# A change to a kernel

A Trainium2 kernel in raw Bass for eight cores. Each change is traced through the code before it is run; then its result is given, and at the end why.

## The inputs

From the reference program:

~~~python
D_MODEL = 1024
BATCH = 8
SEQ = 2048
DEPTH = 1
Q_BLOCK = 128
POOL_WIDTH = D_MODEL // 2
POOL_WINDOWS = (2, 4, 8, 16)
N_POOL_GROUPS = len(POOL_WINDOWS)
POOL_GROUP = POOL_WIDTH // N_POOL_GROUPS
SB_HEAD_DIM = 64
SB_HEADS = (D_MODEL // 2) // SB_HEAD_DIM
SB_WIDTH = SB_HEADS * SB_HEAD_DIM
IN_WIDTH = POOL_WIDTH + 3 * SB_WIDTH
N_BRANCHES = 2
D_FF = 4 * D_MODEL
RMS_EPS = 1e-6
def setup_inputs(seed: int = 0) -> dict:
    key = jax.random.key(seed)
    ks = jax.random.split(key, 20)
    f32 = jnp.float32
    nrm = lambda k, shape, fan_in: jax.random.normal(k, shape, f32) * (fan_in ** -0.5)
    gain = lambda k, n: 1.0 + 0.02 * jax.random.normal(k, (n,), f32)
    return {
        "x": jax.random.normal(ks[0], (BATCH, SEQ, D_MODEL), f32),
        "g_pre_mix": gain(ks[1], D_MODEL),
        "w_in": nrm(ks[2], (D_MODEL, IN_WIDTH), D_MODEL),
        "w_pool_mix": nrm(ks[3], (N_POOL_GROUPS, POOL_GROUP, POOL_GROUP), POOL_GROUP),
        "pool_scale": gain(ks[4], POOL_WIDTH),
        "w_br_pool": nrm(ks[5], (POOL_WIDTH, D_MODEL), POOL_WIDTH),
        "w_br_sb": nrm(ks[6], (SB_WIDTH, D_MODEL), SB_WIDTH),
        "w_gate": nrm(ks[7], (D_MODEL, N_BRANCHES * D_MODEL), D_MODEL),
        "b_gate": 0.01 * jax.random.normal(ks[8], (N_BRANCHES * D_MODEL,), f32),
        "w_out": nrm(ks[9], (D_MODEL, D_MODEL), D_MODEL),
        "g_post_mix": gain(ks[10], D_MODEL),
        "g_pre_mlp": gain(ks[11], D_MODEL),
        "w_up": nrm(ks[12], (D_MODEL, D_FF), D_MODEL),
        "w_down": nrm(ks[13], (D_FF, D_MODEL), D_FF),
        "g_post_mlp": gain(ks[14], D_MODEL),
    }
~~~

## The kernel

This version passes the check below.

~~~python
import numpy as np
import ml_dtypes
from collections import Counter
from contextlib import ExitStack
import concourse.bass as bass
import concourse.mybir as mybir
from concourse.bass_utils import run_bass_kernel_spmd
F32 = mybir.dt.float32
BF16 = mybir.dt.bfloat16
I32 = mybir.dt.int32
AF = mybir.ActivationFunctionType
ALU = mybir.AluOpType
S = 2048
D = 1024
NT = S // 128
NP = 4
EPS = 1e-6
MAGIC = 1597463007.0
WIN = (2, 4, 8, 16)
NB = 3
UNITS = []
def _add(kind, p, n, j=0):
    for i in range(n):
        UNITS.append((kind, p, i, j))
for _p in range(2):
    for _kind in ("T1", "Q", "K", "V"):
        _add(_kind, _p, 4)
for _p in range(2):
    _add("U", _p, 4)
for _p in range(NP):
    for _dc in range(9):
        if _dc < 8:
            UNITS.append(("GA", _p, _dc, 0))
            UNITS.append(("GB", _p, _dc, 0))
        if _p == 0 and _dc in (1, 2):
            _add("PM", _dc - 1, 4)
        if _dc:
            UNITS.append(("BP", _p, _dc - 1, 0))
            UNITS.append(("BS", _p, _dc - 1, 0))
    if _p + 2 < NP:
        _add("T1", _p + 2, 4)
    for _t in range(4):
        _add("O", _p, 2, _t)
    if _p + 2 < NP:
        for _kind in "UQKV":
            _add(_kind, _p + 2, 4)
    _add("T2", _p, 4)
    if _p + 2 < NP:
        _add("PM", _p + 2, 4)
    _add("UP", _p, 32)
    for _half in range(2):
        for _pair in range(2):
            for _j in range(4):
                UNITS.append(("DN", _p, 2 * _pair, 4 * _half + _j))
                UNITS.append(("DN", _p, 2 * _pair + 1, 4 * _half + _j))
AT_U = {u: n for n, u in enumerate(UNITS)}
COST = {"T1": 1.5, "T2": 1.5, "PM": 1, "BP": 4, "BS": 4}
BANK = {}
DONE = {}
ACTS = {}
VECS = {}
RELS = {}
FREED = []
_nd = _na = _nv = _nr = 0
for _u in UNITS:
    _kind, _p, _i, _j = _u
    _first, _last = (_j % 4 == 0, _j % 4 == 3) if _kind == "DN" else (True, True)
    if _first:
        BANK[_u] = len(FREED)
        FREED.append(None)
    else:
        BANK[_u] = BANK[(_kind, _p, _i, _j - 1)]
    if _last:
        _nd += 1
        if _kind in ("BP", "BS", "UP", "O") or (_kind == "DN" and _j == 7):
            _nv += 1
            FREED[BANK[_u]] = ("v", _nv)
        else:
            _na += 1
            FREED[BANK[_u]] = ("a", _na)
        if _kind == "UP":
            _nr += 1
    DONE[_u], ACTS[_u], VECS[_u], RELS[_u] = _nd, _na, _nv, _nr
CHUNKS = []
CHUNK_OF = {}
def _chunk(key, units):
    for u in units:
        CHUNK_OF[u] = len(CHUNKS)
    CHUNKS.append((key, units[-1]))
for _c, _kind in enumerate("QKVU"):
    _chunk(("win", (1, 2, 3, 0)[_c]), [(_kind, p, i, 0) for p in range(2) for i in range(4)])
for _p in range(NP):
    for _dc in range(8):
        _chunk(("g", _dc), [(k, _p, _dc, 0) for k in ("GA", "GB", "BP", "BS")])
    for _dh in range(2):
        _chunk(("o", _dh), [("O", _p, _dh, t) for t in range(4)])
    if _p + 2 < NP:
        for _c, _kind in enumerate("UQKV"):
            _chunk(("win", _c), [(_kind, _p + 2, i, 0) for i in range(4)])
    for _f in range(8):
        _chunk(("up", _f), [("UP", _p, 4 * _f + i, 0) for i in range(4)])
    for _half in range(2):
        for _j in range(4):
            _chunk(("dn", 4 * _half + _j), [("DN", _p, t, 4 * _half + _j) for t in range(4)])
USE = []
_uses = Counter()
for _key, _u in CHUNKS:
    _uses[_key] += 1
    USE.append(_uses[_key])
COPIES = list(_uses)
OPENS = {}
for _u in UNITS:
    if _u in CHUNK_OF:
        OPENS.setdefault(CHUNK_OF[_u], _u)
def store_use(key):
    return 1 if key[0] in ("win", "o") or key[1] % 2 == 0 else 2
def is_cast(m):
    return USE[m] <= store_use(CHUNKS[m][0])
def is_stored(m):
    return USE[m] == store_use(CHUNKS[m][0])
def casts(m):
    return sum(1 for i in range(m % 4, m + 1, 4) if is_cast(i))
STEPS = []
for _p in range(NP):
    for _hp in range(4):
        for _q in range(4):
            for _c in range(_p, -1, -1):
                STEPS.append(dict(p=_p, hp=_hp, q=_q, c=_c, diag=_c == _p, c0=128 * _q if _c == _p else 0,
                                  first=_q == 0 and _c == _p, last=_q == 3 and _c == 0, grp=4 * _p + _hp))
NST = len(STEPS)
NSLOT = NST + 4
END_OF = [max(n for n, t in enumerate(STEPS) if t["p"] == p) for p in range(NP)]
def _slots():
    out = [0] * len(UNITS)
    n = 0
    for lo, hi, first, last in ((("V", 0, 0, 0), ("GB", 0, 1, 0), 0, 21), (("GA", 0, 2, 0), ("DN", 2, 3, 6), 21, NSLOT)):
        a, b = AT_U[lo], AT_U[hi]
        w = [0.3 + (512 - STEPS[k]["c0"]) / 512 if k < NST else 0.5 for k in range(first, last)]
        total, share = sum(COST.get(UNITS[u][0], 8) for u in range(a, b + 1)), sum(w)
        done = got = 0.0
        for u in range(a, b + 1):
            done += COST.get(UNITS[u][0], 8)
            while n < last and (got + w[n - first]) / share <= done / total + 1e-9:
                got += w[n - first]
                n += 1
            out[u] = n
    for u in range(1, len(UNITS)):
        out[u] = max(out[u], out[u - 1])
    return out
SLOTS = _slots()
for _p in range(NP):
    assert SLOTS[AT_U[("BS", _p, 0, 0)] - 1] >= END_OF[_p] + 5, (_p, SLOTS[AT_U[("BS", _p, 0, 0)] - 1], END_OF[_p])
    if _p > 1:
        assert SLOTS[AT_U[("V", _p, 3, 0)]] <= END_OF[_p - 1] + 1
POOL_AT = {}
for _p in range(NP):
    for _k in range(12):
        _at = AT_U[("U", _p, 0, 0)] + (4 + _k // 2 + 2 * _p if _p < 2 else 4 + _k)
        POOL_AT.setdefault(_at, []).append((_p, _k // 3, _k % 3))
def build_nc():
    nc = bass.Bass("TRN2", target_bir_lowering=False)
    def dram_in(name, shape, dt=F32):
        return nc.dram_tensor(name, list(shape), dt, kind="ExternalInput").ap()
    x_d = dram_in("x", [S, D])
    w_d = {"win": dram_in("w_in", [4, 128, 4096]), "g": dram_in("w_gb", [8, 128, 3072]), "o": dram_in("w_out", [2, 128, 4096]),
           "up": dram_in("w_up", [8, 128, 4096]), "dn": dram_in("w_down", [8, 128, 4096])}
    wpm_d = dram_in("w_pool_mix", [4, 128, 128])
    gains_d = dram_in("gains", [4, 128, D])
    pscale_d = dram_in("pscale", [128, 4])
    bgate_d = dram_in("bgate", [128, 16])
    invcnt_d = dram_in("invcnt", [128, 64])
    ident_d = dram_in("ident", [128, 128], BF16)
    msk_d = dram_in("msk", [128, 512])
    out_d = nc.dram_tensor("out", [S, D], F32, kind="ExternalOutput").ap()
    wbf_d = nc.dram_tensor("wbf", [len(COPIES), 128, 4096], BF16).ap()
    es = ExitStack()
    with es:
        def sb(name, shape, dt):
            return es.enter_context(nc.sbuf_tensor(name, list(shape), dt))
        def sem(name):
            return es.enter_context(nc.semaphore(name))
        KT_ = sb("KT", [128, 8192], BF16)
        VV_ = sb("VV", [128, 8192], BF16)
        QT_ = sb("QT", [128, 4096], BF16)
        HT_ = sb("HT", [128, 8192], BF16)
        OT_ = sb("OT", [128, 4096], BF16)
        YP_ = sb("YP", [128, 4096], BF16)
        ATB = sb("ATB", [128, 16384], BF16)
        H2_ = sb("H2", [128, 4096], BF16)
        WS = sb("WS", [128, 16384], BF16)
        RR_ = sb("RR", [128, 2052], F32)
        AA_ = sb("AA", [128, 3072], BF16)
        AS_ = sb("AS", [128, 2048], BF16)
        MSK = sb("MSK", [128, 512], F32)
        GN = sb("GN", [128, 4096], F32)
        X1 = sb("X1", [128, 4096], F32)
        HB = sb("HB", [128, 2048], BF16)
        JK = sb("JK", [128, 1024], BF16)
        IDN = sb("IDN", [128, 128], BF16)
        WPM = sb("WPM", [128, 512], BF16)
        PSC = sb("PSC", [128, 4], F32)
        BGT = sb("BGT", [128, 16], F32)
        ICN = sb("ICN", [128, 64], F32)
        UH = sb("UH", [128, 64], F32)
        ST = sb("ST", [128, 192], F32)
        PZ = [es.enter_context(nc.psum_tensor("pz%d" % i, [128, 512], F32)) for i in range(3)]
        PT = es.enter_context(nc.psum_tensor("pt", [128, 1024], BF16))
        PO = es.enter_context(nc.psum_tensor("po", [128, 512], F32))
        PD = [es.enter_context(nc.psum_tensor("pd%d" % i, [128, 512], F32)) for i in range(NB)]
        KT = KT_[:].rearrange("p (c t) -> p c t", c=4)
        VV = VV_[:].rearrange("p (t e) -> p t e", t=16)
        QT = [QT_[:, i * 2048:(i + 1) * 2048].rearrange("p (c t) -> p c t", c=4) for i in range(2)]
        HT = [HT_[:, i * 4096:(i + 1) * 4096].rearrange("p (k t) -> p k t", k=8) for i in range(2)]
        OT = [OT_[:, i * 2048:(i + 1) * 2048].rearrange("p (c t) -> p c t", c=4) for i in range(2)]
        YP = [YP_[:, i * 2048:(i + 1) * 2048].rearrange("p (c t) -> p c t", c=4) for i in range(2)]
        H2 = H2_[:].rearrange("p (k t) -> p k t", k=8)
        AT = ATB[:].rearrange("p (c t) -> p c t", c=32)
        MT = ATB[:, 0:4096].rearrange("p (c t) -> p c t", c=8)
        ATf, H2f, HBf = ATB[:].bitcast(F32), H2_[:].bitcast(F32), HB[:].bitcast(F32)
        RR = [RR_[:, i * 1026:(i + 1) * 1026].rearrange("p (h n) -> p h n", h=2) for i in range(2)]
        AA = [AA_[:, i * 1024:(i + 1) * 1024].rearrange("p (h n) -> p h n", h=2) for i in range(3)]
        AS = [AS_[:, i * 1024:(i + 1) * 1024].rearrange("p (h n) -> p h n", h=2) for i in range(2)]
        PT3 = PT[:].rearrange("p (h n) -> p h n", h=2)
        HBS = [HB[:, 0:1024], HB[:, 1024:2048]]
        HALF = [HBf[:, 0:512], HBf[:, 512:1024]]
        SIG = [[ATf[:, 2048 + (2 * i + b) * 512:2560 + (2 * i + b) * 512] for b in range(2)] for i in range(2)]
        PRD = [[ATf[:, 4096 + (2 * i + b) * 512:4608 + (2 * i + b) * 512] for b in range(2)] for i in range(2)]
        OS = [ATf[:, 2048 + t * 1024:3072 + t * 1024] for t in range(4)]
        FFS = [H2f[:, t * 512:(t + 1) * 512] for t in range(4)]
        G1, G2, G3, G4 = [GN[:, i * 1024:(i + 1) * 1024] for i in range(4)]
        def x1(t):
            return X1[:, t * 1024:(t + 1) * 1024]
        def xs(i):
            if i < 8:
                return ATf[:, i * 1024:(i + 1) * 1024]
            return ATf[:, 6144 + (i % 4) * 1024:7168 + (i % 4) * 1024] if i % 4 < 2 else H2f[:, (i % 4 - 2) * 1024:(i % 4 - 1) * 1024]
        def plt_of(p):
            return ATB[:, 2048:4096] if p == 1 else ATB[:, 0:2048]
        def upool(p, i):
            if p == 1:
                return X1[:, i * 528:(i + 1) * 528]
            return ATf[:, 6144 + i * 528:6672 + i * 528] if i < 3 else H2f[:, (i - 3) * 528:(i - 2) * 528]
        def bank(u):
            return PD[BANK[u] % NB][:]
        def st(base, i, n=1):
            return ST[:, base + i:base + i + n]
        MS1, MSO, MSP, MSX, MSA, MSB, R1, RO, RX, RD, VA, VB, T16 = 0, 16, 32, 48, 64, 80, 96, 112, 128, 144, 160, 164, 168
        def slot(m):
            return WS[:, (m % 4) * 4096:(m % 4) * 4096 + 4096]
        def wblk(u, b, n=128):
            base = (CHUNK_OF[u] % 4) * 4096 + b * 128
            return WS[:, base:base + n]
        s_idn, s_msk, s_icn, s_psc, s_bgt, s_wpm = sem("idn"), sem("msk"), sem("icn"), sem("psc"), sem("bgt"), sem("wpm")
        s_gain = [sem("gain%d" % i) for i in range(4)]
        s_x = [sem("xin%d" % i) for i in range(NT)]
        s_r = [sem("resid%d" % i) for i in range(4)]
        s_w = [sem("wslot%d" % i) for i in range(4)]
        s_v = [sem("wback%d" % i) for i in range(4)]
        s_c = [sem("wcopy%d" % i) for i in range(len(COPIES))]
        s_out = sem("out")
        dmm, da, dv, rel, dnc = sem("dense_mm"), sem("dense_act"), sem("dense_vec"), sem("relu"), sem("down_chunk")
        sq, hb1, hb6, xa, mt_d, plt, vs = (sem("squares"), sem("h"), sem("h2"), sem("x1"), sem("merged"), sem("pooled"),
                                           sem("vec_chain"))
        dfa, dfb, fin = sem("down_a"), sem("down_b"), sem("final")
        qk_d, sg_d, rc_d, sc_d, su_d = sem("qk"), sem("sig"), sem("carry"), sem("scan"), sem("att")
        tr_d, ev_d, av_d, ot_d = sem("att_tr"), sem("att_ev"), sem("av"), sem("ot")
        order = [("x", i) for i in range(8)]
        for p in range(NP):
            order += [("x", 4 * p + 8 + t) for t in range(4) if p + 2 < NP]
            for t in range(4):
                order += [("o", 4 * p + t), ("p", 4 * p + t)]
            order += [("x1", 4 * p + t) for t in range(4)]
            order += [("da", 4 * p + t) for t in range(4)] + [("db", 4 * p + t) for t in range(4)]
        nsq = {k: i + 1 for i, k in enumerate(order)}
        def freed(e, u):
            if BANK[u] >= NB:
                kind, n = FREED[BANK[u] - NB]
                e.wait_ge(da if kind == "a" else dv, n)
        def released(e, m):
            kind, p, i, j = CHUNKS[m][1]
            if kind == "DN" and j % 4 < 3:
                e.wait_ge(dnc, 6 * p + 3 * (j // 4) + j % 4 + 1)
            else:
                e.wait_ge(dmm, DONE[CHUNKS[m][1]])
        def stored(e, m):
            if is_stored(m):
                e.wait_ge(s_c[COPIES.index(CHUNKS[m][0])], 16)
        def landed(e, m):
            n = casts(m)
            if is_cast(m):
                e.wait_ge(s_w[m % 4], 16 * n)
            else:
                e.wait_ge(s_v[m % 4], 16 * (m // 4 + 1 - n))
        def tensor(e):
            def attend(n):
                if n < NST:
                    t = STEPS[n]
                    p, hp, q, c, c0 = t["p"], t["hp"], t["q"], t["c"], t["c0"]
                    if n == 0 or STEPS[n - 1]["p"] != p:
                        e.wait_ge(da, ACTS[("K", p, 3, 0)])
                    if n:
                        e.wait_ge(sc_d, 2 * n - 1)
                    for hd in range(2):
                        rows = slice(64 * hd, 64 * hd + 64)
                        i = e.matmul(PZ[(2 * n + hd) % 3][:, c0:512], QT[p % 2][rows, hp, q * 128:q * 128 + 128],
                                     KT[rows, hp, c * 512 + c0:c * 512 + 512], start=True, stop=True)
                    i.then_inc(qk_d, 1)
                m = n - 2
                if 0 <= m < NST:
                    t = STEPS[m]
                    e.wait_ge(su_d, m + 1)
                    if m:
                        e.wait_ge(ev_d, m)
                    for hd in range(2):
                        for b in range(t["c0"] // 128, 4):
                            i = e.transpose(PT3[:, hd, b * 128:b * 128 + 128], AA[m % 3][:, hd, b * 128:b * 128 + 128], IDN[:])
                    i.then_inc(tr_d, 1)
                m = n - 3
                if 0 <= m < NST:
                    t = STEPS[m]
                    hp, q, c, b0 = t["hp"], t["q"], t["c"], t["c0"] // 128
                    e.wait_ge(ev_d, m + 1)
                    if t["first"] and t["grp"]:
                        e.wait_ge(ot_d, t["grp"])
                    if t["first"] and t["hp"] == 0:
                        e.wait_ge(da, ACTS[("V", t["p"], 3, 0)])
                    for b in range(b0, 4):
                        for hd in range(2):
                            i = e.matmul(PO[64 * hd:64 * hd + 64, q * 128:q * 128 + 128],
                                         VV[:, 4 * c + b, (2 * hp + hd) * 64:(2 * hp + hd) * 64 + 64],
                                         AS[m % 2][:, hd, b * 128:b * 128 + 128], start=t["first"] and b == b0,
                                         stop=c == 0 and b == 3, skip_group_check=True)
                    i.then_inc(av_d, 1)
            e.wait_ge(s_idn, 16)
            for n, u in enumerate(UNITS):
                kind, p, a, j = u
                if kind != "DN" or j % 4 == 0:
                    freed(e, u)
                if u in CHUNK_OF and OPENS[CHUNK_OF[u]] == u:
                    landed(e, CHUNK_OF[u])
                if kind in ("T1", "T2"):
                    e.wait_ge(hb1 if kind == "T1" else hb6, 4 * p + a + 1)
                    for k in range(8):
                        i = e.transpose(bank(u).bitcast(BF16)[:, k * 128:(k + 1) * 128], HBS[a % 2][:, k * 128:(k + 1) * 128], IDN[:])
                elif kind in ("Q", "K", "U"):
                    e.wait_ge(da, ACTS[("T1", p, 3, 0)])
                    for k in range(8):
                        i = e.matmul(bank(u), wblk(u, 4 * k + a), HT[p % 2][:, k, :], start=k == 0, stop=k == 7)
                elif kind == "V":
                    for k in range(8):
                        i = e.matmul(bank(u), HT[p % 2][:, k, a * 128:(a + 1) * 128], wblk(u, 4 * k, 512), start=k == 0, stop=k == 7)
                elif kind == "PM":
                    if p == 0 and a == 0:
                        e.wait_ge(s_wpm, 16)
                    e.wait_ge(plt, 4 * p + a + 1)
                    i = e.matmul(bank(u), WPM[:, a * 128:(a + 1) * 128], plt_of(p)[:, a * 512:(a + 1) * 512], start=True, stop=True)
                elif kind in ("GA", "GB"):
                    for k in range(8):
                        i = e.matmul(bank(u), wblk(u, (0 if kind == "GA" else 8) + k), HT[p % 2][:, k, :], start=k == 0, stop=k == 7)
                elif kind in ("BP", "BS"):
                    src = YP[p % 2] if kind == "BP" else OT[p % 2]
                    if a == 0 and kind == "BP":
                        e.wait_ge(da, ACTS[("PM", p, 3, 0)])
                    elif a == 0:
                        e.wait_ge(ot_d, 4 * p + 4)
                    for k in range(4):
                        i = e.matmul(bank(u), wblk(u, (16 if kind == "BP" else 20) + k), src[:, k, :], start=k == 0, stop=k == 3)
                elif kind == "O":
                    for k in range(8):
                        if a == 0 and j == 0 and k in (0, 6, 7):
                            e.wait_ge(mt_d, 8 * p + max(6, k + 1))
                        i = e.matmul(bank(u), MT[:, k, j * 128:(j + 1) * 128], wblk(u, 4 * k, 512), start=k == 0, stop=k == 7)
                elif kind == "UP":
                    if a == 0:
                        e.wait_ge(da, ACTS[("T2", p, 3, 0)])
                    for k in range(8):
                        i = e.matmul(bank(u), wblk(u, 8 * (a % 4) + k), H2[:, k, :], start=k == 0, stop=k == 7)
                else:
                    if j < 4 and a == 0:
                        e.wait_ge(dv, VECS[("UP", p, 8 * j + 7, 0)])
                    for f in range(8):
                        i = e.matmul(bank(u), AT[:, 8 * (j % 4) + f, a * 128:(a + 1) * 128], wblk(u, 4 * f, 512),
                                     start=j % 4 == 0 and f == 0, stop=j % 4 == 3 and f == 7)
                if kind != "DN" or j % 4 == 3:
                    i.then_inc(dmm, 1)
                elif a == 3:
                    i.then_inc(dnc, 1)
                for k in range(SLOTS[n - 1] if n else 0, SLOTS[n]):
                    attend(k)
        def scalar(e):
            def square(key, src, dst, junk):
                if nsq[key] > 1:
                    e.wait_ge(sq, nsq[key] - 1)
                e.activation(junk, src, AF.Square, scale=0.5, accum_out=dst).then_inc(sq, 1)
            def square_x(i):
                e.wait_ge(s_x[i], 16)
                square(("x", i), xs(i), st(MS1, i), JK[:])
            def square_x1(p, t):
                e.wait_ge(xa, 4 * p + t + 1)
                square(("x1", 4 * p + t), x1(t), st(MSX, 4 * p + t), JK[:])
            def attend(n):
                m = n - 4
                if 0 <= m < NST and STEPS[m]["last"]:
                    e.wait_ge(av_d, m + 1)
                    e.activation(OT[STEPS[m]["p"] % 2][:, STEPS[m]["hp"], :], PO[:], AF.Copy).then_inc(ot_d, 1)
                if n < NST:
                    c0 = STEPS[n]["c0"]
                    e.wait_ge(qk_d, n + 1)
                    for hd in range(2):
                        z = PZ[(2 * n + hd) % 3][:, c0:512]
                        e.activation(z, z, AF.Sigmoid, scale=-1.0).then_inc(sg_d, 1)
                m = n - 2
                if 0 <= m < NST:
                    c0 = STEPS[m]["c0"]
                    e.wait_ge(tr_d, m + 1)
                    if m >= 2:
                        e.wait_ge(av_d, m - 1)
                    e.activation(AS[m % 2][:, :, c0:512], PT3[:, :, c0:512], AF.Copy).then_inc(ev_d, 1)
            square_x(0)
            square_x(1)
            for n, u in enumerate(UNITS):
                kind, p, a, j = u
                if kind == "T1" and p == 0 and a == 0:
                    square_x(2)
                    square_x(3)
                if kind == "Q" and p == 0:
                    square_x(4 + a)
                if kind == "GA" and 2 <= a < 6 and p + 2 < NP:
                    square_x(4 * p + 8 + a - 2)
                b = UNITS[n - 5]
                if b[0] == "O" and b[1] < 2 and b[2] == 1 and b[3] % 2:
                    square_x1(b[1], b[3] - 1)
                    square_x1(b[1], b[3])
                if kind != "DN" or j % 4 == 3:
                    e.wait_ge(dmm, DONE[u])
                if kind in ("T1", "T2"):
                    dst = HT[p % 2] if kind == "T1" else H2
                    if kind == "T2" and a == 0 and p + 2 < NP:
                        e.wait_ge(plt, 4 * p + 12)
                    e.activation(dst[:, :, a * 128:(a + 1) * 128], bank(u).bitcast(BF16).rearrange("p (k t) -> p k t", k=8),
                                 AF.Copy).then_inc(da, 1)
                elif kind == "Q":
                    e.activation(QT[p % 2][:, a, :], bank(u), AF.Copy, scale=0.125).then_inc(da, 1)
                elif kind == "K":
                    e.activation(KT[:, a, p * 512:(p + 1) * 512], bank(u), AF.Copy).then_inc(da, 1)
                elif kind == "V":
                    e.activation(VV[:, 4 * p + a, :], bank(u), AF.Copy).then_inc(da, 1)
                elif kind == "U":
                    if a == 0:
                        e.wait_ge(hb1, 8 if p < 2 else 4 * p + 4)
                    e.activation(upool(p, a)[:, 0:512], bank(u), AF.Copy).then_inc(da, 1)
                elif kind == "PM":
                    e.activation(YP[p % 2][:, a, :], bank(u), AF.Copy, scale=PSC[:, a:a + 1]).then_inc(da, 1)
                elif kind in ("GA", "GB"):
                    b = 0 if kind == "GA" else 1
                    if p == 0 and a == 0 and b == 0:
                        e.wait_ge(s_psc, 16)
                        e.wait_ge(s_bgt, 16)
                    if a >= 2:
                        e.wait_ge(dv, VECS[("BP" if b == 0 else "BS", p, a - 2, 0)])
                    e.activation(SIG[a % 2][b], bank(u), AF.Sigmoid, bias=BGT[:, 8 * b + a:8 * b + a + 1]).then_inc(da, 1)
                elif kind == "O":
                    square(("o" if a == 0 else "p", 4 * p + j), bank(u), st(MSO if a == 0 else MSP, 4 * p + j), JK[:, 0:512])
                    if a == 1 and j == 3 and p >= 2:
                        for t in range(4):
                            square_x1(p, t)
                elif kind == "UP":
                    if a >= 2:
                        e.wait_ge(dv, VECS[("UP", p, a - 2, 0)])
                    e.activation(HALF[a % 2], bank(u), AF.Relu).then_inc(rel, 1)
                elif kind == "DN" and j == 3:
                    e.activation(FFS[a], bank(u), AF.Copy).then_inc(da, 1)
                    e.wait_ge(da, ACTS[u])
                    square(("da", 4 * p + a), FFS[a], st(MSA, 4 * p + a), JK[:, 0:512])
                elif kind == "DN" and j == 7:
                    square(("db", 4 * p + a), bank(u), st(MSB, 4 * p + a), JK[:, 0:512])
                for k in range(SLOTS[n - 1] if n else 0, SLOTS[n]):
                    attend(k)
        def vector(e):
            k = 0
            def chain(i):
                nonlocal k
                k += 1
                i.then_inc(vs, 1)
                e.wait_ge(vs, k)
            def rsqrt(v, y, w, n):
                chain(e.tensor_scalar(out=y.bitcast(I32), in0=v.bitcast(I32), scalar1=-0.5, scalar2=MAGIC, op0=ALU.mult, op1=ALU.add))
                for c in (-3.0, -12.0):
                    if n == 1:
                        chain(e.tensor_scalar(out=w, in0=y, scalar1=y, scalar2=v, op0=ALU.mult, op1=ALU.mult))
                    else:
                        chain(e.tensor_tensor(out=w, in0=y, in1=y, op=ALU.mult))
                        chain(e.tensor_tensor(out=w, in0=w, in1=v, op=ALU.mult))
                    chain(e.scalar_tensor_tensor(out=y, in0=w, scalar=c, in1=y, op0=ALU.add, op1=ALU.mult))
            def rstd(out, i, n, ms, more=None):
                if more is None:
                    chain(e.tensor_scalar(out=st(VA, 0, n), in0=st(ms, i, n), scalar1=256 * EPS, scalar2=None, op0=ALU.add))
                else:
                    chain(e.scalar_tensor_tensor(out=st(VA, 0, n), in0=st(ms, i, n), scalar=256 * EPS, in1=st(more, i, n),
                                                 op0=ALU.add, op1=ALU.add))
                rsqrt(st(VA, 0, n), st(out, i, n), st(VB, 0, n), n)
            def norm_x(i, stats):
                e.wait_ge(sq, nsq[("x", i + stats - 1 if stats else i)])
                if stats:
                    rstd(R1, i, stats, MS1)
                if i % 4 >= 2 or i in (4, 5):
                    e.wait_ge(dmm, DONE[("T1", (i - 2) // 4, (i - 2) % 4, 0)])
                e.scalar_tensor_tensor(out=HBS[i % 2], in0=xs(i), scalar=st(R1, i), in1=G1, op0=ALU.mult, op1=ALU.mult).then_inc(hb1, 1)
            def norm_x1(p, t):
                if t >= 2:
                    e.wait_ge(dmm, DONE[("T2", p, t - 2, 0)])
                e.scalar_tensor_tensor(out=HBS[t % 2], in0=x1(t), scalar=st(RX, 4 * p + t), in1=G3, op0=ALU.mult,
                                       op1=ALU.mult).then_inc(hb6, 1)
            def rstd_out(p, t):
                e.wait_ge(sq, nsq[("p", 4 * p + t + 1)])
                rstd(RO, 4 * p + t, 2, MSO, MSP)
            def add_out(p, t):
                e.wait_ge(s_r[t], 16 * (p + 1))
                e.wait_ge(dv, VECS[("O", p, 1, t)])
                e.scalar_tensor_tensor(out=x1(t), in0=OS[t], scalar=st(RO, 4 * p + t), in1=x1(t), op0=ALU.mult, op1=ALU.add).then_inc(xa, 1)
            def rstd_x1(p, t):
                e.wait_ge(sq, nsq[("x1", 4 * p + t + 1)])
                rstd(RX, 4 * p + t, 2, MSX)
            def pooling(p, g, part):
                u, sa, sb_ = upool(p, g), upool(p, 4), upool(p, 5)
                out = plt_of(p)[:, g * 512:(g + 1) * 512]
                cv = sb_ if g in (1, 3) else sa
                if part == 0:
                    e.wait_ge(da, ACTS[("U", p, g, 0)])
                    if p == 0 and g == 0:
                        e.wait_ge(hb1, 8)
                        e.wait_ge(s_icn, 16)
                    if p == 0:
                        chain(e.memset(u[:, 512:528], 0.0))
                    else:
                        chain(e.tensor_copy(u[:, 512:528], UH[:, g * 16:(g + 1) * 16]))
                    if p < NP - 1:
                        chain(e.tensor_copy(UH[:, g * 16:(g + 1) * 16], u[:, 0:16]))
                    chain(e.tensor_tensor(out=sa[:, 0:527], in0=u[:, 0:527], in1=u[:, 1:528], op=ALU.add))
                elif part == 1:
                    if g >= 1:
                        chain(e.tensor_tensor(out=sb_[:, 0:525], in0=sa[:, 0:525], in1=sa[:, 2:527], op=ALU.add))
                    if g >= 2:
                        chain(e.tensor_tensor(out=sa[:, 0:521], in0=sb_[:, 0:521], in1=sb_[:, 4:525], op=ALU.add))
                else:
                    if g >= 3:
                        chain(e.tensor_tensor(out=sb_[:, 0:513], in0=sa[:, 0:513], in1=sa[:, 8:521], op=ALU.add))
                    i = e.scalar_tensor_tensor(out=out, in0=cv[:, 0:512], scalar=1.0 / WIN[g], in1=u[:, 0:512], op0=ALU.mult,
                                               op1=ALU.subtract)
                    if p == 0:
                        chain(i)
                        chain(e.tensor_tensor(out=st(T16, 0, 16), in0=cv[:, 496:512], in1=ICN[:, g * 16:(g + 1) * 16], op=ALU.mult))
                        i = e.tensor_tensor(out=out[:, 496:512], in0=st(T16, 0, 16), in1=u[:, 496:512], op=ALU.subtract)
                    i.then_inc(plt, 1)
                    e.wait_ge(plt, 4 * p + g + 1)
            def attend(n):
                if n < NST:
                    t = STEPS[n]
                    c0, r, prev = t["c0"], RR[n % 2], RR[(n - 1) % 2]
                    if n == 0:
                        e.wait_ge(s_msk, 16)
                    if n >= 2:
                        e.wait_ge(su_d, n - 1)
                    if n:
                        e.wait_ge(sc_d, 2 * n)
                    for hd in range(2):
                        e.wait_ge(sg_d, 2 * n + hd + 1)
                        e.tensor_tensor_scan(out=r[:, hd, c0 + 1:513], data0=PZ[(2 * n + hd) % 3][:, c0:512],
                                             data1=MSK[:, 0:512 - c0], initial=1.0 if t["diag"] else prev[:, hd, 512:513],
                                             op0=ALU.mult, op1=ALU.max if t["diag"] else ALU.bypass).then_inc(sc_d, 1)
            e.wait_ge(s_gain[0], 16)
            norm_x(0, 1)
            norm_x(1, 1)
            for n, u in enumerate(UNITS):
                kind, p, a, j = u
                if kind == "T1" and a < 2:
                    norm_x(4 * p + 2 + a, 2 if p == 0 and a == 0 else 0)
                if kind == "Q" and p == 0 and a == 3:
                    norm_x(4, 4)
                    norm_x(5, 0)
                for q, g, part in POOL_AT.get(n, []):
                    pooling(q, g, part)
                for ago, b in ((1, UNITS[n - 1]), (2, UNITS[n - 2]), (3, UNITS[n - 3]), (7, UNITS[n - 7]), (8, UNITS[n - 8])):
                    if b[0] == "O" and b[1] < 2 and b[2] == 1 and b[3] % 2:
                        if ago == 1:
                            rstd_out(b[1], b[3] - 1)
                        elif ago in (2, 3):
                            add_out(b[1], b[3] - 3 + ago)
                        elif ago == 7:
                            rstd_x1(b[1], b[3] - 1)
                        elif b[3] == 1:
                            norm_x1(b[1], 0)
                            norm_x1(b[1], 1)
                if kind in ("BP", "BS"):
                    b = 0 if kind == "BP" else 1
                    e.wait_ge(dmm, DONE[u])
                    e.wait_ge(da, ACTS[("GA" if b == 0 else "GB", p, a, 0)])
                    if a >= 2:
                        e.wait_ge(mt_d, 8 * p + a - 1)
                    e.tensor_tensor(out=PRD[a % 2][b], in0=bank(u), in1=SIG[a % 2][b], op=ALU.mult).then_inc(dv, 1)
                    if b and a == 7 and p + 2 < NP:
                        norm_x(4 * p + 8, 4)
                        norm_x(4 * p + 9, 0)
                elif kind == "O":
                    if p == 0 and j == 0 and a == 0:
                        e.wait_ge(s_gain[1], 16)
                        e.wait_ge(s_gain[2], 16)
                    e.wait_ge(dmm, DONE[u])
                    e.wait_ge(sq, nsq[("o" if a == 0 else "p", 4 * p + j)])
                    e.tensor_tensor(out=OS[j][:, a * 512:(a + 1) * 512], in0=bank(u), in1=G2[:, a * 512:(a + 1) * 512],
                                    op=ALU.mult).then_inc(dv, 1)
                    if p >= 2 and a == 1 and j % 2:
                        rstd_out(p, j - 1)
                        add_out(p, j - 1)
                        add_out(p, j)
                    if p >= 2 and a == 1 and j == 3:
                        rstd_x1(p, 0)
                        norm_x1(p, 0)
                        norm_x1(p, 1)
                        rstd_x1(p, 2)
                elif kind == "T2" and a < 2:
                    norm_x1(p, 2 + a)
                elif kind == "UP":
                    e.wait_ge(dmm, DONE[u])
                    e.wait_ge(rel, RELS[u])
                    e.tensor_tensor(out=AT[:, a, :], in0=bank(u), in1=HALF[a % 2], op=ALU.mult).then_inc(dv, 1)
                elif kind == "DN" and j == 7:
                    i = 4 * p + a
                    e.wait_ge(s_gain[3], 16)
                    e.wait_ge(sq, nsq[("db", i)])
                    rstd(RD, i, 1, MSA, MSB)
                    if a >= 2:
                        e.wait_ge(fin, 2 * i - 2)
                    e.scalar_tensor_tensor(out=HALF[a % 2], in0=bank(u), scalar=st(RD, i), in1=G4[:, 512:1024], op0=ALU.mult,
                                           op1=ALU.mult).then_inc(dv, 1)
                    e.scalar_tensor_tensor(out=FFS[a], in0=FFS[a], scalar=st(RD, i), in1=G4[:, 0:512], op0=ALU.mult,
                                           op1=ALU.mult).then_inc(dfa, 1)
                for m in range(SLOTS[n - 1] if n else 0, SLOTS[n]):
                    attend(m)
        def pool(e):
            def cast(m):
                kind, i = CHUNKS[m][0]
                if m >= 4:
                    released(e, m - 4)
                    stored(e, m - 4)
                e.dma_start(out=slot(m)[:, 0:3072] if kind == "g" else slot(m), in_=w_d[kind][i]).then_inc(s_w[m % 4], 16)
            def first_column(n):
                t = STEPS[n]
                if n >= 2:
                    e.wait_ge(su_d, n - 1)
                if t["diag"]:
                    e.memset(RR[n % 2][:, :, t["c0"]:t["c0"] + 1], 1.0).then_inc(rc_d, 1)
                else:
                    e.tensor_copy(RR[n % 2][:, :, 0:1], RR[(n - 1) % 2][:, :, 512:513]).then_inc(rc_d, 1)
            def attend(n):
                if n < NST:
                    r, c0 = RR[n % 2], STEPS[n]["c0"]
                    e.wait_ge(sc_d, 2 * n + 2)
                    if n + 1 < NST:
                        first_column(n + 1)
                    if n >= 3:
                        e.wait_ge(tr_d, n - 2)
                    e.wait_ge(rc_d, n + 1)
                    e.tensor_tensor(out=AA[n % 3][:, :, c0:512], in0=r[:, :, c0:512], in1=r[:, :, c0 + 1:513],
                                    op=ALU.subtract).then_inc(su_d, 1)
            for m in range(4):
                if m:
                    e.wait_ge(s_x[2 * m + 1], 16)
                cast(m)
            e.dma_start(out=WPM[:].rearrange("p (g d) -> p g d", g=4), in_=wpm_d.rearrange("g p d -> p g d")).then_inc(s_wpm, 16)
            first_column(0)
            for n, u in enumerate(UNITS):
                kind, p, a, j = u
                if kind == "BS":
                    e.wait_ge(dv, VECS[u])
                    e.tensor_tensor(out=MT[:, a, :], in0=PRD[a % 2][0], in1=PRD[a % 2][1], op=ALU.add).then_inc(mt_d, 1)
                elif kind == "DN" and j == 7:
                    e.wait_ge(dv, VECS[u])
                    e.tensor_tensor(out=x1(a)[:, 512:1024], in0=HALF[a % 2], in1=x1(a)[:, 512:1024], op=ALU.add).then_inc(fin, 1)
                    e.wait_ge(dfa, 4 * p + a + 1)
                    e.tensor_tensor(out=x1(a)[:, 0:512], in0=FFS[a], in1=x1(a)[:, 0:512], op=ALU.add).then_inc(fin, 1)
                for k in range(SLOTS[n - 1] if n else 0, SLOTS[n]):
                    attend(k)
                if u in CHUNK_OF and CHUNKS[CHUNK_OF[u]][1] == u:
                    m = CHUNK_OF[u] + 4
                    if m < len(CHUNKS) and is_cast(m):
                        cast(m)
        def sync(e):
            def store(m):
                (kind, i), _ = CHUNKS[m]
                n = 3072 if kind == "g" else 4096
                landed(e, m)
                c = COPIES.index((kind, i))
                e.dma_start(out=wbf_d[c][:, 0:n], in_=slot(m)[:, 0:n]).then_inc(s_c[c], 16)
            def load_x(i):
                e.dma_start(out=xs(i), in_=x_d[i * 128:(i + 1) * 128, :]).then_inc(s_x[i], 16)
            e.dma_start(out=IDN[:], in_=ident_d).then_inc(s_idn, 16)
            for i in range(4):
                load_x(i)
                if i == 0:
                    e.dma_start(out=GN[:, 0:1024], in_=gains_d[0]).then_inc(s_gain[0], 16)
                    e.dma_start(out=PSC[:], in_=pscale_d).then_inc(s_psc, 16)
                    e.dma_start(out=BGT[:], in_=bgate_d).then_inc(s_bgt, 16)
            for i in range(4, 8):
                load_x(i)
            e.dma_start(out=MSK[:], in_=msk_d).then_inc(s_msk, 16)
            e.dma_start(out=ICN[:], in_=invcnt_d).then_inc(s_icn, 16)
            for m in range(len(CHUNKS)):
                (kind, i), last = CHUNKS[m]
                p = last[1]
                if kind == "g" and i == 4 and p + 2 < NP:
                    if p == 0:
                        e.wait_ge(plt, 8)
                    else:
                        e.wait_ge(dmm, DONE[("DN", p - 1, 3, 7)])
                        e.wait_ge(fin, 8 * p)
                    for t in range(4):
                        load_x(4 * p + 8 + t)
                if kind == "g" and i == 5 and p:
                    for t in range(4):
                        e.wait_ge(fin, 8 * p - 6 + 2 * t)
                        e.dma_start(out=out_d[(4 * p - 4 + t) * 128:(4 * p - 3 + t) * 128, :], in_=x1(t)).then_inc(s_out, 16)
                if kind == "g" and i == 7:
                    if p == 0:
                        for b in range(1, 4):
                            e.dma_start(out=GN[:, b * 1024:(b + 1) * 1024], in_=gains_d[b]).then_inc(s_gain[b], 16)
                    else:
                        e.wait_ge(s_out, 64 * p)
                    for t in range(4):
                        e.dma_start(out=x1(t), in_=x_d[(4 * p + t) * 128:(4 * p + t + 1) * 128, :]).then_inc(s_r[t], 16)
                n = 3072 if kind == "g" else 4096
                if not is_cast(m):
                    c = COPIES.index((kind, i))
                    released(e, m - 4)
                    stored(e, m - 4)
                    e.wait_ge(s_c[c], 16)
                    e.dma_start(out=slot(m)[:, 0:n], in_=wbf_d[c][:, 0:n]).then_inc(s_v[m % 4], 16)
                if m and is_stored(m - 1):
                    store(m - 1)
            for t in range(4):
                e.wait_ge(fin, 26 + 2 * t)
                e.dma_start(out=out_d[(12 + t) * 128:(13 + t) * 128, :], in_=x1(t)).then_inc(s_out, 16)
            e.wait_ge(s_out, 16 * NT)
        with nc.Block() as block:
            block.tensor(tensor)
            block.scalar(scalar)
            block.vector(vector)
            block.gpsimd(pool)
            block.sync(sync)
    return nc
_NC_CACHE = {}
def _consts():
    bf = ml_dtypes.bfloat16
    p = np.arange(128)[:, None]
    c = np.arange(128)[None, :]
    ident = (p == c).astype(np.float32).astype(bf)
    msk = np.zeros((128, 512), np.float32)
    msk[:, 0:128] = c <= p
    invcnt = np.zeros((128, 64), np.float32)
    for g, w in enumerate(WIN):
        t = 15 - np.arange(16)
        invcnt[:, g * 16:(g + 1) * 16] = (1.0 / np.minimum(t + 1, w))[None, :]
    return ident, msk, invcnt
def _turn(a):
    return np.ascontiguousarray(a.reshape(NP, 512, D)[:, ::-1].reshape(S, D))
def _columns(w, n):
    k, c = w.shape[0] // 128, w.shape[1] // n
    return np.ascontiguousarray(w.reshape(k, 128, n, c).transpose(2, 1, 0, 3).reshape(n, 128, k * c))
def kernel(x, g_pre_mix, w_in, w_pool_mix, pool_scale, w_br_pool, w_br_sb, w_gate, b_gate,
           w_out, g_post_mix, g_pre_mlp, w_up, w_down, g_post_mlp):
    f = lambda a: np.ascontiguousarray(np.asarray(a, dtype=np.float32))
    x = f(x)
    B = x.shape[0]
    if "main" not in _NC_CACHE:
        _NC_CACHE["main"] = build_nc()
    nc = _NC_CACHE["main"]
    ident, msk, invcnt = _consts()
    gains = np.stack([np.broadcast_to(f(g)[None, :], (128, D)) for g in
                      (g_pre_mix, g_post_mix, g_pre_mlp, g_post_mlp)]).copy()
    pscale = np.ascontiguousarray(f(pool_scale).reshape(4, 128).T)
    bgate = np.ascontiguousarray(f(b_gate).reshape(16, 128).T)
    gate = f(w_gate)
    w_gb = np.concatenate([_columns(gate[:, 0:D], 8), _columns(gate[:, D:], 8), _columns(f(w_br_pool), 8), _columns(f(w_br_sb), 8)],
                          axis=2)
    up = f(w_up).reshape(8, 128, 8, 4, 128).transpose(2, 1, 3, 0, 4).reshape(8, 128, 4096)
    down = f(w_down).reshape(4, 8, 128, 2, 512).transpose(3, 0, 2, 1, 4).reshape(8, 128, 4096)
    shared = {
        "w_in": _columns(f(w_in), 4), "w_gb": np.ascontiguousarray(w_gb), "w_out": _columns(f(w_out), 2),
        "w_up": np.ascontiguousarray(up), "w_down": np.ascontiguousarray(down), "w_pool_mix": f(w_pool_mix),
        "gains": gains, "pscale": pscale, "bgate": bgate, "invcnt": invcnt, "ident": ident, "msk": msk,
    }
    in_maps = [dict(shared, x=_turn(x[b])) for b in range(B)]
    res = run_bass_kernel_spmd(nc, in_maps, core_ids=list(range(B)))
    out = np.stack([_turn(np.asarray(r["out"], dtype=np.float32)) for r in res.results], axis=0)
    return out
~~~

## The check

Each version is built for the chip and then run in the instruction-level simulator with its race detector on. The run must end, and the outputs must be finite and agree with the reference within bounds. A version can fail by a data race, a semaphore race, a deadlock, NaN or inf, wrong values, a read of memory that it has not written, or a refusal by the build. The simulator fills memory that was never written with NaN and refuses most reads of bytes that still belong to an earlier tile.

## Change 1, to the kernel above

~~~diff
--- before.py
+++ after.py
@@ -128,7 +128,10 @@
                 STEPS.append(dict(p=_p, hp=_hp, q=_q, c=_c, diag=_c == _p, c0=128 * _q if _c == _p else 0,
                                   first=_q == 0 and _c == _p, last=_q == 3 and _c == 0, grp=4 * _p + _hp))
 NST = len(STEPS)
-NSLOT = NST + 4
+NSLOT = NST + 5
+TURNED = []
+for _t in STEPS:
+    TURNED.append((TURNED[-1] if TURNED else 0) + (32 if _t["c0"] else 16))
 END_OF = [max(n for n, t in enumerate(STEPS) if t["p"] == p) for p in range(NP)]
 def _slots():
     out = [0] * len(UNITS)
@@ -149,7 +152,7 @@
     return out
 SLOTS = _slots()
 for _p in range(NP):
-    assert SLOTS[AT_U[("BS", _p, 0, 0)] - 1] >= END_OF[_p] + 5, (_p, SLOTS[AT_U[("BS", _p, 0, 0)] - 1], END_OF[_p])
+    assert SLOTS[AT_U[("BS", _p, 0, 0)] - 1] >= END_OF[_p] + 6, (_p, SLOTS[AT_U[("BS", _p, 0, 0)] - 1], END_OF[_p])
     if _p > 1:
         assert SLOTS[AT_U[("V", _p, 3, 0)]] <= END_OF[_p - 1] + 1
 POOL_AT = {}
@@ -190,7 +193,7 @@
         WS = sb("WS", [128, 16384], BF16)
         RR_ = sb("RR", [128, 2052], F32)
         AA_ = sb("AA", [128, 3072], BF16)
-        AS_ = sb("AS", [128, 2048], BF16)
+        AS_ = sb("AS", [128, 3072], BF16)
         MSK = sb("MSK", [128, 512], F32)
         GN = sb("GN", [128, 4096], F32)
         X1 = sb("X1", [128, 4096], F32)
@@ -203,8 +206,7 @@
         ICN = sb("ICN", [128, 64], F32)
         UH = sb("UH", [128, 64], F32)
         ST = sb("ST", [128, 192], F32)
-        PZ = [es.enter_context(nc.psum_tensor("pz%d" % i, [128, 512], F32)) for i in range(3)]
-        PT = es.enter_context(nc.psum_tensor("pt", [128, 1024], BF16))
+        PZ = [es.enter_context(nc.psum_tensor("pz%d" % i, [128, 512], F32)) for i in range(4)]
         PO = es.enter_context(nc.psum_tensor("po", [128, 512], F32))
         PD = [es.enter_context(nc.psum_tensor("pd%d" % i, [128, 512], F32)) for i in range(NB)]
         KT = KT_[:].rearrange("p (c t) -> p c t", c=4)
@@ -219,8 +221,7 @@
         ATf, H2f, HBf = ATB[:].bitcast(F32), H2_[:].bitcast(F32), HB[:].bitcast(F32)
         RR = [RR_[:, i * 1026:(i + 1) * 1026].rearrange("p (h n) -> p h n", h=2) for i in range(2)]
         AA = [AA_[:, i * 1024:(i + 1) * 1024].rearrange("p (h n) -> p h n", h=2) for i in range(3)]
-        AS = [AS_[:, i * 1024:(i + 1) * 1024].rearrange("p (h n) -> p h n", h=2) for i in range(2)]
-        PT3 = PT[:].rearrange("p (h n) -> p h n", h=2)
+        AS = [AS_[:, i * 1024:(i + 1) * 1024].rearrange("p (h n) -> p h n", h=2) for i in range(3)]
         HBS = [HB[:, 0:1024], HB[:, 1024:2048]]
         HALF = [HBf[:, 0:512], HBf[:, 512:1024]]
         SIG = [[ATf[:, 2048 + (2 * i + b) * 512:2560 + (2 * i + b) * 512] for b in range(2)] for i in range(2)]
@@ -263,7 +264,7 @@
                                            sem("vec_chain"))
         dfa, dfb, fin = sem("down_a"), sem("down_b"), sem("final")
         qk_d, sg_d, rc_d, sc_d, su_d = sem("qk"), sem("sig"), sem("carry"), sem("scan"), sem("att")
-        tr_d, ev_d, av_d, ot_d = sem("att_tr"), sem("att_ev"), sem("av"), sem("ot")
+        tr_d, av_d, ot_d = sem("att_tr"), sem("av"), sem("ot")
         order = [("x", i) for i in range(8)]
         for p in range(NP):
             order += [("x", 4 * p + 8 + t) for t in range(4) if p + 2 < NP]
@@ -298,28 +299,18 @@
                     p, hp, q, c, c0 = t["p"], t["hp"], t["q"], t["c"], t["c0"]
                     if n == 0 or STEPS[n - 1]["p"] != p:
                         e.wait_ge(da, ACTS[("K", p, 3, 0)])
-                    if n:
-                        e.wait_ge(sc_d, 2 * n - 1)
+                    if n >= 2:
+                        e.wait_ge(sc_d, 2 * n - 2)
                     for hd in range(2):
                         rows = slice(64 * hd, 64 * hd + 64)
-                        i = e.matmul(PZ[(2 * n + hd) % 3][:, c0:512], QT[p % 2][rows, hp, q * 128:q * 128 + 128],
+                        i = e.matmul(PZ[(2 * n + hd) % 4][:, c0:512], QT[p % 2][rows, hp, q * 128:q * 128 + 128],
                                      KT[rows, hp, c * 512 + c0:c * 512 + 512], start=True, stop=True)
                     i.then_inc(qk_d, 1)
-                m = n - 2
-                if 0 <= m < NST:
-                    t = STEPS[m]
-                    e.wait_ge(su_d, m + 1)
-                    if m:
-                        e.wait_ge(ev_d, m)
-                    for hd in range(2):
-                        for b in range(t["c0"] // 128, 4):
-                            i = e.transpose(PT3[:, hd, b * 128:b * 128 + 128], AA[m % 3][:, hd, b * 128:b * 128 + 128], IDN[:])
-                    i.then_inc(tr_d, 1)
-                m = n - 3
+                m = n - 4
                 if 0 <= m < NST:
                     t = STEPS[m]
                     hp, q, c, b0 = t["hp"], t["q"], t["c"], t["c0"] // 128
-                    e.wait_ge(ev_d, m + 1)
+                    e.wait_ge(tr_d, TURNED[m])
                     if t["first"] and t["grp"]:
                         e.wait_ge(ot_d, t["grp"])
                     if t["first"] and t["hp"] == 0:
@@ -328,7 +319,7 @@
                         for hd in range(2):
                             i = e.matmul(PO[64 * hd:64 * hd + 64, q * 128:q * 128 + 128],
                                          VV[:, 4 * c + b, (2 * hp + hd) * 64:(2 * hp + hd) * 64 + 64],
-                                         AS[m % 2][:, hd, b * 128:b * 128 + 128], start=t["first"] and b == b0,
+                                         AS[m % 3][:, hd, b * 128:b * 128 + 128], start=t["first"] and b == b0,
                                          stop=c == 0 and b == 3, skip_group_check=True)
                     i.then_inc(av_d, 1)
             e.wait_ge(s_idn, 16)
@@ -399,7 +390,7 @@
                 e.wait_ge(xa, 4 * p + t + 1)
                 square(("x1", 4 * p + t), x1(t), st(MSX, 4 * p + t), JK[:])
             def attend(n):
-                m = n - 4
+                m = n - 5
                 if 0 <= m < NST and STEPS[m]["last"]:
                     e.wait_ge(av_d, m + 1)
                     e.activation(OT[STEPS[m]["p"] % 2][:, STEPS[m]["hp"], :], PO[:], AF.Copy).then_inc(ot_d, 1)
@@ -407,15 +398,8 @@
                     c0 = STEPS[n]["c0"]
                     e.wait_ge(qk_d, n + 1)
                     for hd in range(2):
-                        z = PZ[(2 * n + hd) % 3][:, c0:512]
+                        z = PZ[(2 * n + hd) % 4][:, c0:512]
                         e.activation(z, z, AF.Sigmoid, scale=-1.0).then_inc(sg_d, 1)
-                m = n - 2
-                if 0 <= m < NST:
-                    c0 = STEPS[m]["c0"]
-                    e.wait_ge(tr_d, m + 1)
-                    if m >= 2:
-                        e.wait_ge(av_d, m - 1)
-                    e.activation(AS[m % 2][:, :, c0:512], PT3[:, :, c0:512], AF.Copy).then_inc(ev_d, 1)
             square_x(0)
             square_x(1)
             for n, u in enumerate(UNITS):
@@ -565,7 +549,7 @@
                         e.wait_ge(sc_d, 2 * n)
                     for hd in range(2):
                         e.wait_ge(sg_d, 2 * n + hd + 1)
-                        e.tensor_tensor_scan(out=r[:, hd, c0 + 1:513], data0=PZ[(2 * n + hd) % 3][:, c0:512],
+                        e.tensor_tensor_scan(out=r[:, hd, c0 + 1:513], data0=PZ[(2 * n + hd) % 4][:, c0:512],
                                              data1=MSK[:, 0:512 - c0], initial=1.0 if t["diag"] else prev[:, hd, 512:513],
                                              op0=ALU.mult, op1=ALU.max if t["diag"] else ALU.bypass).then_inc(sc_d, 1)
             e.wait_ge(s_gain[0], 16)
@@ -659,7 +643,7 @@
                     if n + 1 < NST:
                         first_column(n + 1)
                     if n >= 3:
-                        e.wait_ge(tr_d, n - 2)
+                        e.wait_ge(tr_d, TURNED[n - 3])
                     e.wait_ge(rc_d, n + 1)
                     e.tensor_tensor(out=AA[n % 3][:, :, c0:512], in0=r[:, :, c0:512], in1=r[:, :, c0 + 1:513],
                                     op=ALU.subtract).then_inc(su_d, 1)
@@ -705,7 +689,7 @@
                 load_x(i)
             e.dma_start(out=MSK[:], in_=msk_d).then_inc(s_msk, 16)
             e.dma_start(out=ICN[:], in_=invcnt_d).then_inc(s_icn, 16)
-            for m in range(len(CHUNKS)):
+            def feed(m):
                 (kind, i), last = CHUNKS[m]
                 p = last[1]
                 if kind == "g" and i == 4 and p + 2 < NP:
@@ -737,6 +721,27 @@
                     e.dma_start(out=slot(m)[:, 0:n], in_=wbf_d[c][:, 0:n]).then_inc(s_v[m % 4], 16)
                 if m and is_stored(m - 1):
                     store(m - 1)
+            def attend(n):
+                m = n - 1
+                if 0 <= m < NST:
+                    c0 = STEPS[m]["c0"]
+                    e.wait_ge(su_d, m + 1)
+                    if m >= 3:
+                        e.wait_ge(av_d, m - 2)
+                    if c0:
+                        for hd in range(2):
+                            e.dma_start_transpose(AS[m % 3][:, hd, c0:512].rearrange("p (b q) -> p b q", q=128),
+                                                  AA[m % 3][:, hd, c0:512]).then_inc(tr_d, 16)
+                    else:
+                        e.dma_start_transpose(AS_[:, m % 3 * 1024:m % 3 * 1024 + 1024].rearrange("p (b q) -> p b q", q=128),
+                                              AA_[:, m % 3 * 1024:m % 3 * 1024 + 1024]).then_inc(tr_d, 16)
+            for m in range(4):
+                feed(m)
+            for n, u in enumerate(UNITS):
+                for k in range(SLOTS[n - 1] if n else 0, SLOTS[n]):
+                    attend(k)
+                if u in CHUNK_OF and CHUNKS[CHUNK_OF[u]][1] == u and CHUNK_OF[u] + 4 < len(CHUNKS):
+                    feed(CHUNK_OF[u] + 4)
             for t in range(4):
                 e.wait_ge(fin, 26 + 2 * t)
                 e.dma_start(out=out_d[(12 + t) * 128:(13 + t) * 128, :], in_=x1(t)).then_inc(s_out, 16)
~~~

### Trace

1. The hunks in order.
- `NSLOT` becomes `NST + 5`, and `TURNED` holds a running count of 32 per step with nonzero `c0`, else 16.
- The `BS` assertion asks for `END_OF + 6`.
- `AS_` grows from 2048 to 3072 columns. `PT` goes, and `PZ` has four banks. `AS` has three slots, and `PT3` goes.
- `ev_d` is dropped.
- Tensor: QK waits `sc_d >= 2n-2`, the PE transposes go, and AV moves to `m = n - 4` and waits `tr_d >= TURNED[m]`.
- Scalar: the OT copy moves to `n - 5`, the `AS` evacuation goes, and `PZ` is taken modulo 4.
- Vector: `PZ` is taken modulo 4.
- Pool: `AA` reuse waits `tr_d >= TURNED[n-3]`.
- Sync: the chunk loop becomes `feed(m)` driven by `UNITS`. A new `attend` issues `dma_start_transpose` from `AA` to `AS`, each adding 16 to `tr_d`.

2. Slot counts and assertions. NST is 16+32+48+64 = 160, NSLOT is 165, and `END_OF` is 15, 47, 95, 159. For p=0 the first range ends at 21, and 15+6 = 21, so it holds exactly. The second range has step weight 29.85+56.4+77.2+2.5 = 165.95 and unit cost 876+912+758 = 2546. At BP(1,0) the cost is 912, giving weight 59.4; slot count 53 needs 36.1. At BP(2,0) it is 1824, giving 118.9; slot count 101 needs 92.5. For p=3 all 165 are out, and 159+6 = 165. V(2,3) at 354 gives 23.1, below the 31.15 that would exceed 48. V(3,3) at 1266 gives 82.5, below the 87.55 that would exceed 96. No assertion fires.

3. Space. SBUF bytes per partition: KT, VV and HT 49152; QT, OT, YP and H2 32768; ATB and WS 65536; RR 8208; AA 6144; AS 6144; MSK 2048; GN and X1 32768; HB 4096; JK 2048; IDN 256; WPM 1024; PSC, BGT, ICN, UH and ST 1360. The sum is 211552. The Trainium skill's SBUF page gives about 208 KiB usable, so it fits with about 1,200 bytes left. PSUM has 4 + 1 + 3 = 8 banks of 2 KiB, exactly full.

4. Does QK overwrite a live `PZ` bank? Step n uses banks 2n%4 and (2n+1)%4, last used by step n-2. `sc_d` reaches 2n-2 when both scans of step n-2 are done. Step 2 waits for 2, and step 159 waits for 316. The sigmoid precedes its scan through `sg_d`, and the two heads use different banks. Closed by `e.wait_ge(sc_d, 2 * n - 2)`.

5. Are the transpose operands sound? Both tensors are bf16 in SBUF, on 128 partitions, issued from SP. Offsets are multiples of 256 bytes. With `c0 == 0` the input [128,1024] makes eight blocks into [128,8,128]. With c0=128, each head makes three blocks. This matches the removed per-block PE transposes and what AV reads at `AS[m % 3][:, hd, b * 128:...]`. Only SP issues transposes, so the two-stream corruption hazard is absent. The Trainium skill does not say how the builder limits this call's shapes.

6. Is slot reuse ordered, supposing `tr_d` meant what it says? DMA m writes `AS[m%3]` after `av_d >= m-2`, so AV m-3 has finished. It reads `AA[m%3]` after `su_d >= m+1`. Pool rewrites `AA[n%3]` after `TURNED[n-3]`. The indices are right; everything rests on the meaning of `tr_d`.

7. Can sync block in its new order? Attend n waits `su_d >= n`, from pool attend n-1, and `av_d >= n-3`, from PE attend n, which needs only DMA n-4. Neither is circular. Feed(g4) at p=0 follows BS(0,0) and waits `plt >= 8`. The p=1 pooling ends 11 units after U(1,0), and BS(0,0) is 13 after, so it is met. Scalar needs `s_x[8]` only at GA(0,2), the next unit. `store(m-1)` waits for a cast that pool issued at an earlier unit. At p=1, g4 waits for `fin >= 8` from DN units of p=0, already past. No cycle appears.

8. OT drain. For the last step m, AV is in PE attend m+4 and the copy is in scalar attend m+5, waiting `av_d >= m+1`. The next group's first AV waits `ot_d` in PE attend m+5, after it has already issued that attend's QK. Closed by `e.wait_ge(ot_d, t["grp"])`.

9. What does `tr_d >= TURNED[m]` prove? The first steps are q=0, c0=0 (16), q=1, c0=128 (32), q=2 (32), so TURNED is 16, 48, 80. AV 0 waits for 16. DMA 0 waits for `su_d >= 1`; the two of step 1 wait for `su_d >= 2`; the two of step 2 wait for `su_d >= 3`. No `av_d` wait applies below m=3, and sync itself never waits on `tr_d`. So up to five DMAs, worth 80, can be outstanding on one semaphore when PE waits for 16.

10. Does another engine hold step 1's DMA back until step 0's has landed? `su_d` reaches 2 from pool attend 1, where `if n >= 3` skips the `tr_d` wait. Pool attend 3 first waits for `TURNED[0]`, by which time steps 1 and 2 may already be issued. In a middle trip m=80, DMA 81 needs `av_d >= 79` and DMA 82 needs `av_d >= 80`, meaning AV 78 and AV 79. Neither needs DMA 80 to be complete. Thus AV 80's wait coexists with DMAs 81 and 82. Near the end, m=157, DMAs 158 and 159 are likewise free.

11. Can queue order rescue it? The Trainium skill's DMA page says completion is not FIFO per issuing engine, and that a semaphore shared by two DMAs in flight can pass the earlier threshold on the later one's engine increments. AV 0's 16 may therefore include increments from step 1's DMAs while part of DMA 0 is unwritten. The same holds for pool's `TURNED[n-3]`, which would let it overwrite `AA` under a live read. The kernel's other DMA waits use one semaphore per item (`s_x[i]`) or slot (`s_w[m % 4]`), or wait for the whole batch (`s_out`). This new wait does neither.

12. Weighing. Space, banks, slot indices, assertions and queue order close. The fault is `tr_d` shared by transposes of up to three steps, waited on at intermediate totals; its structure is present from the first attention steps. The early-read data race follows from the same ambiguous wait, so the semaphore race is the one to be met first. What remains uncertain is whether the builder accepts the transpose shape and whether the detector treats same-queue DMAs as ordered. The forecast is a semaphore race on `tr_d`.

Verdict before the run: it fails with a semaphore race (chance of passing: 22 in 100).

### Result

The version failed with a semaphore race.

~~~text
SemaphoreRace: PE (I-287) waits for semaphore $189 att_tr >= 16, which can be met by SP (I-11851) (incremented it to 16) and also by SP (I-11857) (incremented it to 80): on hardware the wait may pass after either.
~~~

## Trying a fix

Step 9 of the trace found this fault: PE's wait at `att_tr >= 16` is `TURNED[0]`, while the SP increment to 80 is `TURNED[2]`, step 2's total. Each of the three slots needs its own semaphore and running count, which also mends Pool's `TURNED[n - 3]` wait.

~~~diff
--- before.py
+++ after.py
@@ -132,5 +132,5 @@
 TURNED = []
 for _t in STEPS:
-    TURNED.append((TURNED[-1] if TURNED else 0) + (32 if _t["c0"] else 16))
+    TURNED.append((TURNED[-3] if len(TURNED) >= 3 else 0) + (32 if _t["c0"] else 16))
 END_OF = [max(n for n, t in enumerate(STEPS) if t["p"] == p) for p in range(NP)]
 def _slots():
@@ -265,5 +265,5 @@
         dfa, dfb, fin = sem("down_a"), sem("down_b"), sem("final")
         qk_d, sg_d, rc_d, sc_d, su_d = sem("qk"), sem("sig"), sem("carry"), sem("scan"), sem("att")
-        tr_d, av_d, ot_d = sem("att_tr"), sem("av"), sem("ot")
+        tr_d, av_d, ot_d = [sem("att_tr%d" % i) for i in range(3)], sem("av"), sem("ot")
         order = [("x", i) for i in range(8)]
         for p in range(NP):
@@ -311,5 +311,5 @@
                     t = STEPS[m]
                     hp, q, c, b0 = t["hp"], t["q"], t["c"], t["c0"] // 128
-                    e.wait_ge(tr_d, TURNED[m])
+                    e.wait_ge(tr_d[m % 3], TURNED[m])
                     if t["first"] and t["grp"]:
                         e.wait_ge(ot_d, t["grp"])
@@ -644,5 +644,5 @@
                         first_column(n + 1)
                     if n >= 3:
-                        e.wait_ge(tr_d, TURNED[n - 3])
+                        e.wait_ge(tr_d[n % 3], TURNED[n - 3])
                     e.wait_ge(rc_d, n + 1)
                     e.tensor_tensor(out=AA[n % 3][:, :, c0:512], in0=r[:, :, c0:512], in1=r[:, :, c0 + 1:513],
@@ -732,8 +732,8 @@
                         for hd in range(2):
                             e.dma_start_transpose(AS[m % 3][:, hd, c0:512].rearrange("p (b q) -> p b q", q=128),
-                                                  AA[m % 3][:, hd, c0:512]).then_inc(tr_d, 16)
+                                                  AA[m % 3][:, hd, c0:512]).then_inc(tr_d[m % 3], 16)
                     else:
                         e.dma_start_transpose(AS_[:, m % 3 * 1024:m % 3 * 1024 + 1024].rearrange("p (b q) -> p b q", q=128),
-                                              AA_[:, m % 3 * 1024:m % 3 * 1024 + 1024]).then_inc(tr_d, 16)
+                                              AA_[:, m % 3 * 1024:m % 3 * 1024 + 1024]).then_inc(tr_d[m % 3], 16)
             for m in range(4):
                 feed(m)
~~~

The next transpose on a slot, step m+3, needs `av_d >= m + 1`, after PE's wait, and `su_d >= m + 4`, after Pool's wait. Both transposes of a diagonal step are counted together. Two more semaphores are used and no more SBUF. The remaining risk is a fault hidden so far: a wrong block layout from the eight-block transpose, or an ordering lost in sync's new loop. Those looked sound, so a pass is likelier. Chance of passing: 82 in 100.

The patched version passed the check.

The run confirms that three semaphores with per-slot totals close the race, and that the build accepts the transposes; the patched version was not run on a chip. The patch cures the fault in PE's and Pool's waits and keeps the overlap across three slots. "Both transposes of a diagonal step" is too wide: a diagonal step with `q` 0 has `c0` 0 and issues one. No run tested Pool's hunk alone.

## Why change 1 failed

The Trainium skill's DMA page gives the rule: completion is not FIFO per issuing engine, and two DMAs in flight on one semaphore can fill an earlier threshold. Before the change PE did the transposes itself, in program order, with one increment per step. A chip could be harmed (not run): AV could read `AS` before it lands, and Pool could rewrite `AA` under a transpose.

The trace in hindsight. The forecast before the run was right. Step 9 decided it, and steps 10 and 11 closed the rescues by `su_d`, `av_d` and queue order; all three hold. The space total of step 3, 211552 bytes with about 1,200 left, recounts. Step 12's doubts are settled: the detector does not take SP queue order as completion order, and the patched version, with the same transposes, shows that the build accepts their shapes. Step 12's early-read data race is in no message; the patched version removes its cause.

To carry over. When a step's synchronous engine work becomes DMAs issued several steps ahead, check each wait on an intermediate count: every increment that it does not count must be ordered after the wait, or after the increments that it does count. One semaphore per slot in flight, with the slot's next use held until the wait has passed, is one way to get this and keeps the overlap.
